# A change to a kernel

A Trainium2 kernel in raw Bass. Each change is traced through the code before it is run; then its result is given, and at the end why.

## The inputs

From the reference program:

~~~python
D_MODEL = 1024
BATCH = 1
SEQ = 1024
DEPTH = 1
HEAD_DIM = 64
MIX_WIDTH = D_MODEL
A_WIDTH = D_MODEL // 4
A_HEADS = A_WIDTH // HEAD_DIM
A_DK = HEAD_DIM
A_DV = HEAD_DIM
B_WIDTH = D_MODEL // 2
B_BLOCKS = B_WIDTH // HEAD_DIM
B_CONV = 4
LRU_C = 8.0
C_WIDTH = MIX_WIDTH - A_WIDTH - B_WIDTH
C_HEADS = C_WIDTH // HEAD_DIM
C_DV = HEAD_DIM
C_DK = C_DV // 2
C_GATE_RANK = 16
C_GATE_NORM = 16.0
CHUNK = 64
D_FF = 2688
FFN_CONV = 3
EPS = 1e-6
F_FLOOR = 1e-20
IN_SIZES = (A_HEADS * A_DK, A_HEADS * A_DK, A_HEADS * A_DV, A_HEADS * A_DV,
            B_WIDTH, B_WIDTH,
            C_HEADS * C_DK, C_HEADS * C_DK, C_WIDTH, C_WIDTH, C_GATE_RANK)
IN_SPLITS = tuple(int(s) for s in np.cumsum(IN_SIZES)[:-1])
IN_COLS = int(sum(IN_SIZES))
DEPTH_2 = 2
D_MIX = D_MODEL
DIFF_HEADS = D_MIX // 256
DIFF_QK_DIM = HEAD_DIM
DIFF_V_DIM = 2 * HEAD_DIM
DSA_HEADS = D_MIX // 256
DSA_DIM = HEAD_DIM
IDX_HEADS = D_MIX // 128
IDX_DIM = HEAD_DIM
FOX_HEADS = D_MIX // 256
def setup_inputs(seed=0):
    out = dict(first_inputs(seed))
    for name, value in second_inputs(seed + 1).items():
        if name != "x":
            out[name + "_2"] = value
    return out
def setup_inputs(seed=0):
    import zlib
    import numpy as np
    out = dict(_drawn_inputs(seed))
    spreads = {}
    factors = {'hgrn_norm': 3.836,
     'rg_b_a': 6.26,
     'rg_b_x': 4.231,
     'gla_b_gate': 4.09,
     'gla_norm': 3.833,
     'b_f_2': 64.0,
     'lam_q1_2': 4.803,
     'lam_k1_2': 7.592,
     'lam_q2_2': 3.426,
     'lam_k2_2': 3.443,
     'g_subln_2': 22.646}
    for name, (base, spread) in spreads.items():
        noise = np.random.default_rng([zlib.crc32(name.encode()), seed]).standard_normal(out[name].shape)
        drawn = base * np.exp(spread * noise) if base else spread * noise
        out[name] = jnp.asarray(drawn.astype(out[name].dtype))
    for name, factor in factors.items():
        out[name] = (out[name] * factor).astype(out[name].dtype)
    return out
~~~

## The kernel

This version passes the check below. Parts that the changes do not touch are left out, as marked.

~~~python
import math
from contextlib import ExitStack
import numpy as np
import concourse.bass as bass
from concourse import mybir
FP32 = mybir.dt.float32
FP32R = mybir.dt.float32r
BF16 = mybir.dt.bfloat16
INT32 = mybir.dt.int32
ACT = mybir.ActivationFunctionType
ALU = mybir.AluOpType
AX = mybir.AxisListType
P = 128
S = 1024
D = 1024
NT = S // P
KT = D // P
HALF = 512
# ... lines 19 to 34 left out
PASS_ROWS = [(0, 64), (0, 64), (0, 32), (64, 32)]
# ... lines 36 to 75 left out
class Kit:
    def __init__(self, nc, ctx):
        self.nc, self.ctx = nc, ctx
        self.psum = ctx.enter_context(nc.psum_tensor("psum", [P, 8, HALF], FP32))
# ... lines 80 to 103 left out
    def then(self, instruction):
        self(instruction)
        self.wait()
def sbuf(nc, stack, name, shape, dtype=FP32, side="left"):
    return stack.enter_context(nc.sbuf_tensor(name, shape, dtype, side=side))[(slice(None),) * len(shape)]
# ... lines 109 to 115 left out
def norm_stage(kit, tag, X, XT, ident, gain, bias=None, eps=EPS, keep=False, rest=None,
# ... lines 117 to 121 left out
    gain_in, squares, stats, root, rows, turned, copied, parted, dve_own = (
        kit.sem(f"{tag}_{n}") for n in ("gain_in", "squares", "stats", "root", "rows", "turned", "copied",
                                        "parted", "dve_own"))
    with ExitStack() as mem:
# ... lines 126 to 135 left out
        with nc.Block() as block:
            @block.sync
            def _(sp):
# ... lines 139 to 148 left out
                if store is not None:
                    for t in range(NT):
                        sp.wait_ge(rows, t + 1)
# ... lines 152 to 158 left out
            def _(act):
# ... lines 160 to 170 left out
                for t in range(NT):
                    act.wait_ge(turned, t + 1)
                    act.activation(XT[:, :, t * P:(t + 1) * P],
                                   kit.pair(t % 2).rearrange("p (k n) -> p k n", k=KT),
                                   ACT.Copy).then_inc(copied, 1)
            @block.vector
            def _(dve):
# ... lines 178 to 188 left out
                def norm(t):
# ... lines 190 to 192 left out
                    if layer:
# ... lines 194 to 196 left out
                        dve.tensor_tensor(out, out, B[:, :], ALU.add).then_inc(rows, 1)
                    else:
                        dve.scalar_tensor_tensor(out, X[:, t, :], inv[:, t:t + 1], G[:, :],
                                                 ALU.mult, ALU.mult).then_inc(rows, 1)
# ... lines 201 to 209 left out
            def _(pe):
                for t in range(NT):
                    src = X[:, t, :] if keep else H[:, t % 2, :]
                    pe.wait_ge(rows, t + 1)
# ... lines 214 to 232 left out
def product_stage(kit, tag, XT, rest, items, units, slots=8, rope=None, place=None, rot_place=None, turned_place=None,
# ... lines 234 to 249 left out
    with ExitStack() as mem:
# ... lines 251 to 261 left out
        with nc.Block() as block:
# ... lines 263 to 315 left out
            def _(act):
                own = Own(act, act_own)
                for n in range(len(ropes) + 1):
                    if n < len(ropes):
# ... lines 320 to 322 left out
                        for to in range(4):
                            dst, src = slice(32 * to, 32 * to + 32), slice(32 * (to ^ 1), 32 * (to ^ 1) + 32)
                            act.dma_start(partner[dst, n % turns, :], rot[src, n % turns, :]
                                          ).then_inc(swapped[n % turns], 16)
                    if 0 < n <= len(halves):
                        plain, high, _ = halves[n - 1]
                        act.wait_ge(taken_dve, n)
                        act.activation(high, plain, ACT.Copy).then_inc(high_done, 1)
                def round_on_act(i):
# ... lines 332 to 335 left out
                    act.activation(W1[:, i % PARTS, 0:width], W[:, i % slots, 0:width], ACT.Copy).then_inc(rounded, 1)
# ... lines 337 to 339 left out
                for n, u in enumerate(by_act):
# ... lines 341 to 356 left out
                for n, wide in enumerate(wides):
                    for t in range(NT):
# ... lines 359 to 362 left out
                        wide.take(act, kit.psum[:, t, 0:wide.width], t).then_inc(wide_taken, 1)
                for n, sem in enumerate(stored):
# ... lines 365 to 370 left out
            def _(pool):
                for i, (_, width) in enumerate(items):
# ... lines 373 to 391 left out
            def _(dve):
# ... lines 393 to 396 left out
                def add_partner(n, dst, split):
# ... lines 398 to 401 left out
                    for i, tile in enumerate(split):
                        half = slice(64 * i, 64 * i + 64)
                        last = dve.tensor_tensor(tile[half, :], dst[half, :], partner[half, n % turns, :], ALU.add)
                    last.then_inc(taken_dve, 1)
                for u in by_dve:
                    dve.wait_ge(products, u + 1)
                    out = kit.pair(u % n_pairs)
                    if units[u].by == "rope":
                        n = ropes.index(u)
                        dst, scale, split = units[u].take
# ... lines 412 to 415 left out
                        own(dve.scalar_tensor_tensor(dst, out, scale, cos, ALU.mult, ALU.mult))
                        if n >= turns:
                            dve.wait_ge(swapped[n % turns], 64 * (n // turns))
                        dve.scalar_tensor_tensor(rot[:, n % turns, :], out, scale, sin, ALU.mult,
# ... lines 420 to 430 left out
def copy_into(dst, rows=P, scale=1.0):
    width = dst.free_size()
    return lambda act, psum, own: act.activation(dst, psum[0:rows, 0:width], ACT.Copy, scale=scale)
def copy_parts(plain, high, scale):
    def take(act, psum, own):
        act.activation(plain, psum, ACT.Copy, scale=scale)
        return act.activation(high, psum, ACT.Copy, scale=scale)
    return take
def copy_into_dve(dst):
    width = dst.free_size()
    return lambda dve, psum, own: dve.tensor_copy(dst, psum[:, 0:width])
MIX_ORDER = [4, 5, 6, 7, 8, 9, 10, 11, 13, None, 2, 3, 12, 0, 1]
def mix_stage(kit, XT, rest, d, BX, BG, Q, K, AF, CLR, LF, VA, VC, also):
    nc = kit.nc
    NB, N_PAIRS, PARTS, SLOTS = 4, 3, 2, 2
    U, CLR_UNIT, ON_ACT = len(MIX_ORDER), 9, 12
    w_in = [kit.sem(f"mix_w_in{s}") for s in range(SLOTS)]
    (products, taken_act, taken_dve, split, rounded, bank_done, wide_taken, params, blocks, zeroed, ready, conv, gates,
     sig, decay, root, gelu, done, own_d, own_a, gp_params, low, gp_own, sg, lns, made, low_read, also_in) = (
        kit.sem(f"mix_{n}") for n in (
            "products", "taken_act", "taken_dve", "split", "rounded", "bank_done", "wide_taken", "params", "blocks",
            "zeroed", "ready", "conv", "gates", "sig", "decay", "root", "gelu", "done", "own_d", "own_a",
# ... lines 453 to 457 left out
    rows_of_half = lambda V: V.rearrange("p t n -> p (t n)").rearrange("p (j n) -> p j n", j=NB)
# ... lines 459 to 464 left out
    with ExitStack() as mem:
# ... lines 466 to 473 left out
        with nc.Block() as block:
            @block.sync
            def _(sp):
                for i, (src, width) in enumerate(items):
# ... lines 478 to 480 left out
                    if i == 1:
                        with nc.allow_non_contiguous_dma(reason="a few hundred per-channel parameters"):
                            for n, par_src in enumerate([d["rg_conv_w"][k] for k in range(4)]
# ... lines 484 to 486 left out
                            for n, g_src in enumerate((d["rg_w_a"], d["rg_w_x"])):
# ... lines 488 to 500 left out
            def _(pool):
                for i, (_, width) in enumerate(items):
# ... lines 503 to 511 left out
            def _(pe):
# ... lines 513 to 532 left out
                for u in range(U):
# ... lines 534 to 539 left out
                    for c in range(2):
                        at = slice(c * HALF, (c + 1) * HALF)
# ... lines 542 to 552 left out
                for n in range(2):
                    for k in range(KT):
                        i = U + n * KT + k
                        pe.wait_ge(split, i + 1)
                        for t in range(NT):
                            if k == 0 and n:
                                pe.wait_ge(wide_taken, t + 1)
                            at = slice(t * P, (t + 1) * P)
                            last = three_products(pe, kit.psum[:, t, 0:HALF], XT[:, k, at], rest[:, k, at],
# ... lines 562 to 567 left out
            def _(act):
                def take(u):
                    act.wait_ge(products, u + 1)
                    rows = 16 if u == CLR_UNIT else P
                    act.activation(dst[u], kit.pair(u % N_PAIRS)[0:rows, :], ACT.Copy).then_inc(taken_act, 1)
# ... lines 573 to 585 left out
                for j in range(NB):
                    act.activation(TH[j], R[:, j, :], ACT.Tanh, scale=tmp[:, 3, j:j + 1]).then_inc(own_a, 1)
                for j in range(NB):
                    act.wait_ge(conv, j + 1)
                    act.activation(A[:, j, :], R[:, j, :], ACT.Exp, scale=tmp[:, 4, j:j + 1]).then_inc(own_a, 1)
                    act.wait_ge(own_a, 2 + NB + j + 1)
                    act.activation(R[:, j, :], R[:, j, :], ACT.Exp, scale=tmp[:, 5, j:j + 1]).then_inc(decay, 1)
# ... lines 593 to 605 left out
                act.activation(AK[:, :, :], AF, ACT.Sigmoid, scale=-1.0).then_inc(sg, 1)
# ... lines 607 to 610 left out
                act.activation(E, E, ACT.Exp, scale=-1.0).then_inc(gp_own, 1)
# ... lines 612 to 617 left out
                for n, to in enumerate((VA, VC)):
                    if n:
                        act.wait_ge(low_read, 2)
                    for t in range(NT):
# ... lines 622 to 625 left out
                        act.activation(to[:, t, :], kit.psum[:, t, :], ACT.Copy).then_inc(wide_taken, 1)
            @block.vector
            def _(dve):
                own = Own(dve, own_d)
# ... lines 630 to 698 left out
                dve.sem_inc(low_read, 1)
# ... lines 700 to 702 left out
                dve.sem_inc(low_read, 1)
                dve.wait_ge(lns, 3)
                own(dve.tensor_tensor(LF[:, 0:2, :], LF[:, 0:2, :], AF, ALU.add))
                for u in range(ON_ACT + 1, U):
                    take(u)
                own.wait()
def gla_stage(kit, Q, K, LF, VA, VC, O, XT, X, spare, ident, level, heads, keep):
    nc = kit.nc
    NL = len(LEVELS)
    NP = len(PASS_ROWS)
# ... lines 713 to 722 stand in the diff
    rows_in = [[slice(first + h * dk, first + (h + 1) * dk) for h in range(2)] for first, dk in PASS_ROWS]
    def prep_at(p, c):
        if c < 3:
            return (2 * tile_of[p] + 1, c) if p == 0 or tile_of[p - 1] != tile_of[p] else None
        if CH <= c < CH + 3:
            return (2 * tile_of[p + 1], c - CH) if p + 1 < NP and tile_of[p + 1] != tile_of[p] else None
        return None
    def freed(u):
        p, half = pass_of[u // 2], u % 2
        return NT * (p - 1) + CH * (half + 1) if p else 0
    def levels_of(part):
        return ((0, 1), (2, 3), (4, 5, 6))[part]
    def spread_at(p, c):
        if p == 2 and CH <= c < CH + 3:
            return 6, c - CH
# ... lines 738 to 740 left out
    def weight_count(r):
        n = r % N_R + 1
        return N_Z * (r // N_R) + (n if n < TAIL else n + 1) + 1
    CLEARED = (0, 1, 4, 5, 6, 7)
    with ExitStack() as mem:
        KW = XT[:, 0:NL, :]
        C = XT[:, NL, :]
        QW = flat[:, 0:NL * S].rearrange("p (n c h m) -> p n c h m", n=NL, c=NT, h=2)
        QK = flat[:, NL * S:]
        Z = spare.rearrange("p a n -> p (a n)").rearrange("p (z n) -> p z n", z=4)
        QE = sbuf(nc, mem, "gla_QE", [P, S])
        KL = sbuf(nc, mem, "gla_KL", [P, S])
        EL = sbuf(nc, mem, "gla_EL", [P, NT])
        NR = sbuf(nc, mem, "gla_NR", [P, NT])
# ... lines 755 to 760 stand in the diff
        with nc.Block() as block:
            @block.gpsimd
            def _(pool):
                pool.memset(keep, 1.0).then_inc(kept, 1)
                pool.wait_ge(kept, 1)
                pool.memset(keep.rearrange("p (c n) -> p c n", n=P)[:, :, 0:1], 0.0).then_inc(kept, 1)
                pool.wait_ge(kept, 2)
                n = 0
                for v in CLEARED:
                    p, half = v // 2, v % 2
                    if p:
                        pool.wait_ge(out_done, NT * (p - 1) + CH * (half + 1))
                    stale = (slice(64, P), slice(0, 64)), (), (slice(32, 64), slice(64, P)), (slice(0, 32), slice(32, 64))
                    at = slice(CH * half, CH * (half + 1))
                    for h, r in enumerate(stale[p]):
# ... lines 776 to 780 left out
            def _(dve):
                own = Own(dve, own_d)
                own(dve.memset(SC, 0.0))
                own(dve.memset(ST, 0.0))
                own.wait()
                dve.wait_ge(kept, 2)
                def refer(u, n):
# ... lines 788 to 791 left out
                    if r >= 4:
                        dve.wait_ge(weights, weight_count(r - 4))
                    dve.tensor_tensor(z, c3, ref, ALU.subtract).then_inc(refs, 1)
                def weigh(u, n):
                    g, b = u // 2, LEVELS[n]
                    dve.wait_ge(weights, N_Z * u + (n if n < TAIL else n + 1) + 1)
# ... lines 798 to 800 left out
                    up, down = slice(b, 2 * b), slice(0, b)
                    dve.tensor_tensor(w3[:, :, up], w3[:, :, up], q3[:, :, up], ALU.mult).then_inc(lifted, 1)
                    own(dve.tensor_tensor(w3[:, :, down], w3[:, :, down], k3[:, :, down], ALU.mult))
                def prep(u, part):
                    g = u // 2
                    if part == 0:
                        if freed(u):
                            dve.wait_ge(out_done, freed(u))
# ... lines 809 to 811 left out
                        dve.tensor_scalar(NR[:, CH * (u % 2):CH * (u % 2 + 1)].unsqueeze(2), mid, -1.0, None,
# ... lines 813 to 815 left out
                    elif part == 1:
# ... lines 817 to 821 left out
                    for n in levels_of(part):
                        weigh(u, n)
                    if part == 1:
                        own(dve.tensor_tensor(half_of(QK, u), half_of(Q[:, g, :], u), half_of(K[:, g, :], u), ALU.mult))
                    elif part == 2:
                        own(dve.tensor_tensor(half_of(QE, u), half_of(QE, u), half_of(Q[:, g, :], u), ALU.mult))
                        own(dve.tensor_tensor(half_of(KL, u), half_of(KL, u), half_of(K[:, g, :], u), ALU.mult))
                        own.wait()
                        dve.sem_inc(mixed, 1)
                def place(step):
                    dve.wait_ge(scored, step + 1)
                    if step >= 2:
                        dve.wait_ge(out_done, step - 1)
                    bank = kit.pair(step % 2)
                    first = own.n
                    for n in range(NL + 1):
                        if n >= 2:
                            own.wait(first + n - 1)
                        o = SC[:, step % 2, n % 2]
                        if n == 0:
                            own(dve.copy_predicated(o, DM.unsqueeze(1).to_broadcast([P, 2, P]),
                                                    bank[:, NL * P:NL * P + 2].unsqueeze(2).to_broadcast([P, 2, P])))
                        elif n == 1:
                            own(dve.tensor_copy(o[0:64, :, 64:P], bank[0:64, 0:P].rearrange("p (h m) -> p h m", h=2)))
                        else:
                            b = LEVELS[n - 1]
                            own(dve.copy_predicated(
                                o.rearrange("p h (m w) -> p h m w", w=2 * b)[:, :, :, b:2 * b],
                                LM[:, (n - 1) * 64:n * 64].rearrange("p (m w) -> p m w", w=b)
                                .unsqueeze(1).to_broadcast([P, 2, 64 // b, b]),
                                bank[:, (n - 1) * P:n * P].rearrange("p (h m w) -> p h m w", h=2, w=b)))
                    own.wait()
                    dve.sem_inc(placed, 1)
# ... lines 855 to 881 stand in the diff
            def _(act):
                def bend_first(u):
                    act.wait_ge(cums, u + 1)
                    c3 = half_of(C, u).rearrange("p (m w) -> p m w", w=P)
                    w3 = half_of(KW[:, 0, :], u).rearrange("p (m w) -> p m w", w=P)
                    for m in range(CH):
                        c = CH * (u % 2) + m
                        act.activation(w3[:, m, 64:P], c3[:, m, 64:P], ACT.Exp, bias=NR[:, c:c + 1])
                        last = act.activation(w3[:, m, 0:64], c3[:, m, 0:64], ACT.Exp, scale=-1.0, bias=c3[:, m, 63:64])
                    last.then_inc(weights, 1)
                def bend_state(u):
                    c3 = half_of(C, u).rearrange("p (m w) -> p m w", w=P)
                    k3 = half_of(KL, u).rearrange("p (m w) -> p m w", w=P)
                    act.activation(half_of(QE, u), half_of(C, u), ACT.Exp)
                    act.activation(EL[:, CH * (u % 2):CH * (u % 2 + 1)].unsqueeze(2), c3[:, :, P - 1:P], ACT.Exp)
                    for m in range(CH):
                        last = act.activation(k3[:, m, :], c3[:, m, :], ACT.Exp, scale=-1.0, bias=c3[:, m, P - 1:P])
                    last.then_inc(weights, 1)
                def bend(u, n):
# ... lines 901 to 905 left out
                    act.activation(w[:, :, 0:b], z[:, :, 0:b], ACT.Exp, scale=-1.0).then_inc(weights, 1)
                def part_heads(v, n):
# ... lines 908 to 911 left out
                    w4 = half_of(KW[:, n, :], v).rearrange("p (c m w) -> p c m w", c=CH, w=2 * b)
                    for h, r in enumerate(rows_in[p]):
                        last = act.activation(QW[r, n, CH * half:CH * (half + 1), h, :]
                                              .rearrange("p c (m w) -> p c m w", w=b), w4[r, :, :, b:2 * b], ACT.Copy)
                    last.then_inc(spread, 1)
                def prep(u, part):
                    if part == 0:
                        bend_first(u)
                        bend(u, 1)
                        bend(u, 2)
                    elif part == 1:
                        bend(u, 3)
                        bend(u, 4)
                        bend_state(u)
                    else:
                        bend(u, 5)
                        bend(u, 6)
                    for n in levels_of(part):
                        part_heads(u, n)
# ... lines 931 to 950 stand in the diff
                                part_heads(v, n)
            @block.tensor
            def _(pe):
                def scores(p, c):
                    step = NT * p + c
                    if step >= 2:
                        pe.wait_ge(placed, step - 1)
                    at = slice(c * P, (c + 1) * P)
                    bank = kit.pair(step % 2)
                    pe.wait_ge(mixed, min(2 * p + c // CH, 5) + 1)
                    pe.wait_ge(spread, NL * (2 * p + c // CH + 1))
# ... lines 962 to 967 left out
                def keys(u):
# ... lines 969 to 971 left out
                    for n in range(CH):
                        m = CH * (u % 2) + n
                        last = pe.transpose(kit.psum[:, 4 + u % 2, n * P:(n + 1) * P], KL[:, m * P:(m + 1) * P], ident)
                    last.then_inc(kt_done, 1)
                pe.wait_ge(weights, N_Z - 2)
                spin(kit, pe, 3, 4)
                keys(0)
                scores(0, 0)
                for p in range(NP):
                    V, v_at = (VA, P * p) if p < 2 else (VC, P * (p - 2))
                    for c in range(NT):
                        step = NT * p + c
                        if c % CH == 0:
# ... lines 985 to 998 stand in the diff
                            keys(2 * tile_of[p + 1])
                        if step + 1 < NT * NP:
                            scores(*divmod(step + 1, NT))
                        pe.wait_ge(placed, step + 1)
# ... lines 1003 to 1010 stand in the diff
    also_in = kit.sem(f"{tag}_also_in")
    gain_in, sq, root, gated, sums, rows, turned, copied, own_d = (
        kit.sem(f"{tag}_{n}") for n in ("gain_in", "sq", "root", "gated", "sums", "rows", "turned", "copied",
                                        "own_d"))
    W = heads * width
    with ExitStack() as mem:
        G = sbuf(nc, mem, f"{tag}_G", [P, W])
        SQ = sbuf(nc, mem, f"{tag}_SQ", [P, 2, W])
        ss = sbuf(nc, mem, f"{tag}_ss", [P, NT, heads])
        eps_col = sbuf(nc, mem, f"{tag}_eps", [P, 1])
        with nc.Block() as block:
# ... lines 1022 to 1032 left out
            def _(act):
# ... lines 1034 to 1038 left out
                act.activation(ss, ss, ACT.Sqrt, scale=1.0 / width, bias=eps_col).then_inc(root, 1)
# ... lines 1040 to 1042 left out
                for t in range(NT):
                    act.wait_ge(turned, t + 1)
                    for n, (_, dst) in enumerate(copies):
                        ins = act.activation(dst[:, t * P:(t + 1) * P],
                                             kit.pair(t % 2)[:, n * P:(n + 1) * P], ACT.Copy)
                    ins.then_inc(copied, 1)
            @block.vector
            def _(dve):
                own = Own(dve, own_d)
# ... lines 1052 to 1054 left out
                if scale is not None:
                    own.then(dve.tensor_scalar(G, G, scale, None, ALU.mult))
# ... lines 1057 to 1064 left out
                for t in range(NT):
# ... lines 1066 to 1069 left out
                    for n, (at, w, gate) in enumerate(parts):
                        ins = dve.tensor_tensor(O[:, t, at:at + w], O[:, t, at:at + w], gate[:, t, :], ALU.mult)
                    ins.then_inc(rows, 1)
            @block.tensor
            def _(pe):
                for t in range(NT):
                    pe.wait_ge(rows, t + 1)
                    if t >= 2:
                        pe.wait_ge(copied, t - 1)
                    for n, (c, _) in enumerate(copies):
                        last = pe.transpose(kit.pair(t % 2)[:, n * P:(n + 1) * P],
                                            O[:, t, c * P:(c + 1) * P], ident)
                    last.then_inc(turned, 1)
def residual_stage(kit, tag, tiles, w_view, X, alpha, chunk):
# ... lines 1084 to 1088 left out
    with ExitStack() as mem:
        W = sbuf(nc, mem, f"{tag}_W", [P, 2, K, chunk])
        with nc.Block() as block:
# ... lines 1092 to 1099 left out
            def _(pe):
                spin(kit, pe, 0, 5)
                for c in range(n_chunks):
                    pe.wait_ge(w_in[c % 2], 16 * (c // 2 + 1))
                    for t in range(NT):
# ... lines 1105 to 1107 left out
                        for k in range(K):
                            last = pe.matmul(kit.psum[:, n % 8, 0:chunk], tiles[k][:, t * P:(t + 1) * P],
# ... lines 1110 to 1112 left out
            def _(dve):
                for n in range(n_chunks * NT):
# ... lines 1115 to 1117 left out
                    dve.scalar_tensor_tensor(x, x, alpha, kit.psum[:, n % 8, 0:chunk], ALU.mult, ALU.add
                                             ).then_inc(added, 1)
def ffn_stage(kit, XT, REST, X, d):
# ... lines 1121 to 1127 left out
    params, padded, split, rounded, used, banks, gate_out, conv, gelu, val_out, parts, added, own_d = (
        kit.sem(f"ffn_{n}") for n in ("params", "padded", "split", "rounded", "used", "banks", "gate_out", "conv",
                                      "gelu", "val_out", "parts", "added", "own_d"))
# ... lines 1131 to 1134 left out
    with ExitStack() as mem:
# ... lines 1136 to 1143 left out
        with nc.Block() as block:
# ... lines 1145 to 1158 left out
            def _(pool):
                pool.sem_inc(split, SPLIT_CREDIT)
                with pool.Fori(0, GROUPS) as g:
                    for i in range(ITEMS):
# ... lines 1163 to 1165 left out
                        pool.sem_inc(begun, 1)
# ... lines 1167 to 1170 left out
            def _(pe):
                def wait_weights(g, i):
                    pe.wait_ge(split, ITEMS * g + (i + 1 + SPLIT_CREDIT))
                def product(g, i, pair):
                    wait_weights(g, i)
                    w1, w2 = (a[:, i % SLOTS, :].rearrange("p (k m) -> p k m", k=KT) for a in (W1, W2))
                    for c in range(2):
                        for k in range(KT):
                            at = slice(c * HALF, (c + 1) * HALF)
# ... lines 1180 to 1182 left out
                pe.sem_inc(used, USED_CREDIT)
                with pe.Fori(0, GROUPS) as g:
# ... lines 1185 to 1194 left out
                    for c in range(2):
                        for j in range(GROUP):
# ... lines 1197 to 1200 left out
                            for n, t in enumerate((0, 1, 2, 3, 6, 7, 4, 5)):
# ... lines 1202 to 1205 left out
                                at = slice(t * P, (t + 1) * P)
                                last = three_products(pe, kit.psum[:, t, :], PR1[:, j, at], PR2[:, j, at],
# ... lines 1208 to 1213 left out
            def _(act):
# ... lines 1215 to 1218 left out
                with act.Fori(0, GROUPS) as g:
                    for j in range(GROUP):
                        act.wait_ge(used, ITEMS * g + (2 * j + 1 + USED_CREDIT))
                        act.wait_ge(conv, GROUP * g + (j - 1 + CONV_CREDIT + (j == 0)))
                        act.activation(G[:, j % 2, 2:2 + S], kit.pair(j % 2), ACT.Copy).then_inc(gate_out, 1)
# ... lines 1224 to 1227 left out
            def _(dve):
# ... lines 1229 to 1247 left out
                dve.sem_inc(conv, CONV_CREDIT)
                dve.sem_inc(parts, PARTS_CREDIT)
                dve.sem_inc(added, ADDED_CREDIT)
                with dve.Fori(0, GROUPS) as g:
                    own = Own(dve, own_d, 3 * GROUP * g)
# ... lines 1253 to 1259 left out
                    for c in range(2):
                        for n, t in enumerate((0, 1, 2, 3, 6, 7, 4, 5)):
# ... lines 1262 to 1266 left out
                            dve.tensor_tensor(x, x, kit.psum[:, t, :], ALU.add).then_inc(added, 1)
def first_block(kit, ctx, residual, C, d):
    nc = kit.nc
    ident = C("ident")
# ... lines 1271 to 1273 left out
    with ExitStack() as mem:
        X = sbuf(nc, mem, "X_in", [P, NT, D])
        norm_stage(kit, "mixnorm", X, H1, ident, d["norm_mix"], rest=H2, load=d["x"])
    mix = ExitStack()
    with mix:
# ... lines 1279 to 1282 left out
        VA = sbuf(nc, gla, "VA", [P, NT, 512])
        VC = sbuf(nc, gla, "VC", [P, NT, 512])
# ... lines 1285 to 1299 left out
        gla_stage(kit, Q, K, LF, VA, VC, OM, XT, X, AF, ident, level, heads, keep)
        OT = XT
        head_norm_stage(kit, "hn", OM, [(0, 256, VA[:, :, 256:512]), (256, 256, VC[:, :, 256:512])], 8, 64,
                        [(d["hgrn_norm"], 256), (d["gla_norm"], 256)], EPS,
                        [(n, OT[:, n, :]) for n in range(4)], ident,
# ... lines 1305 to 1309 left out
    kit.free_at = nc.sbuf_base
    H1 = sbuf(nc, ctx, "H1", [P, KT, S], FP32R)
    H2 = sbuf(nc, ctx, "H2", [P, KT, S], FP32R)
    norm_stage(kit, "ffnnorm", X, H1, ident, d["norm_ffn"], rest=H2)
# ... lines 1314 to 1318 left out
def index_stage(kit, IQ, VS, IS, AM, causal, prepare):
    nc = kit.nc
    scored, bent, added, done, own_d = (kit.sem(f"ix_{n}") for n in ("scored", "bent", "added", "done", "own_d"))
    H = 8
    SLOTS = 4
    with ExitStack() as mem:
        R = sbuf(nc, mem, "ix_R", [P, SLOTS, S])
        with nc.Block() as block:
# ... lines 1327 to 1351 left out
            def _(dve):
                own = Own(dve, own_d)
# ... lines 1354 to 1371 left out
class TopK:
    ON_ACT = (2, 4, 6)
    ON_DVE = (3, 5, 7)
    def __init__(self, kit, mem, IS, AM, MB, B, R, causal):
        nc = kit.nc
        self.IS, self.AM, self.MB, self.B, self.R, self.causal = IS, AM, MB, B, R, causal
        self.own_d, self.act_mid, self.act_count = (kit.sem(f"tk_{n}") for n in ("own_d", "act_mid", "act_count"))
        N = 3
        small = lambda n, shape, dtype=FP32: sbuf(nc, mem, f"tk_{n}", shape, dtype)
        self.last, self.left = (small(n, [P, N]) for n in ("last", "left"))
# ... lines 1382 to 1386 left out
    def keys(self, t):
        return slice(keys_at(t), keys_at(t) + P * (t + 1))
    def count_on_act(self, act, upto):
        for i in range(self.rounds, upto):
            act.wait_ge(self.act_mid, i + 1)
            for n, t in enumerate(self.ON_ACT):
                last = act.activation(self.MB[:, self.keys(t)], self.IS[:, self.keys(t)], ACT.Sign,
                                      scale=-1.0, bias=self.mid[:, 3 + n:4 + n], accum_out=self.cnt[:, 3 + n:4 + n])
# ... lines 1395 to 1400 left out
        own = Own(dve, self.own_d)
# ... lines 1402 to 1434 left out
        B, R, last, left = self.B, self.R, self.last, self.left
# ... lines 1436 to 1462 left out
        for step, (a, b) in enumerate(((0, 0), (0, 1), (1, 0))):
# ... lines 1464 to 1474 left out
def attend_stage(kit, tag, q, k, v, O, out_at, room, ident, identb, mask, masked_all, decay=None, beside=None,
                 v_at=lambda h: 0, prepare=None):
# ... lines 1477 to 1480 left out
    rows = [t for t, p in jobs for m in range(2)]
    groups = blocks_of(rows)
    scored, greatest, exped, turned, taken_a, taken_v, summed, out, own_d, aside = (
# ... lines 1484 to 1493 left out
    with ExitStack() as mem:
# ... lines 1495 to 1499 left out
        with nc.Block() as block:
# ... lines 1501 to 1559 left out
            def take_group(eng, g, sem, copy):
# ... lines 1561 to 1564 left out
                copy(PT[:, i % 2, b0:b1, :].rearrange("p b n -> p (b n)"),
                     kit.psum[:, 4 + g % 2, 0:(b1 - b0) * P]).then_inc(sem, 1)
# ... lines 1567 to 1622 left out
def diff_stage(kit, tag, heads, Q, K, v, O, identb, causalb, ident, minus_lam):
# ... lines 1624 to 1628 left out
    scored, greatest, exped, ready, turned, taken_a, taken_v, summed, out, own_d = (
# ... lines 1630 to 1651 left out
    with ExitStack() as mem:
# ... lines 1653 to 1657 left out
        with nc.Block() as block:
# ... lines 1659 to 1696 left out
            def take_group(eng, g, sem, copy):
# ... lines 1698 to 1701 left out
                copy(PT[:, j % 2, b0:b1, :].rearrange("p b n -> p (b n)"),
                     kit.psum[:, 6, 0:(b1 - b0) * P]).then_inc(sem, 1)
            @block.scalar
            def _(act):
                def result(j):
# ... lines 1707 to 1709 left out
                    act.activation(O[:, t, h * P:(h + 1) * P], kit.psum[:, 7, 0:P], ACT.Copy,
                                   scale=inv[:, j, 0:1]).then_inc(out, 1)
# ... lines 1712 to 1755 left out
class Prepare:
    def __init__(self, kit, mem, l, LAM, VS, FB, ident, d):
        nc = kit.nc
        self.nc, self.l, self.LAM, self.VS, self.FB, self.ident, self.d = nc, l, LAM, VS, FB, ident, d
        self.params, self.ff, self.exps, self.own_d, self.own_a, self.turned, self.bent, self.read = (
            kit.sem(f"pr_{n}") for n in ("params", "ff", "exps", "own_d", "own_a", "turned", "bent", "read"))
# ... lines 1762 to 1768 left out
        self.E, self.part = holes[0:4, 0:4, :], holes[0:4, 4:6, :].bitcast(BF16)
# ... lines 1770 to 1785 left out
    def log(self, act):
        act.wait_ge(self.bent, 1)
        act.activation(self.E, self.E, ACT.Exp, scale=-1.0).then_inc(self.own_a, 1)
# ... lines 1789 to 1793 left out
        own = self.own = Own(dve, self.own_d)
# ... lines 1795 to 1800 left out
    def step(self, dve, n):
        own, FF, E, part = self.own, self.FF, self.E, self.part
# ... lines 1803 to 1823 left out
        own, LAM, dots, init = self.own, self.LAM, self.dots, self.init
# ... lines 1825 to 1828 left out
def finish_stage(kit, tag, OD, OS, GATE, w_out, XD, XT, REST, g_subln, keep_scale, ln_g, ln_b, ident):
# ... lines 1830 to 1837 left out
    (gain_in, rows_in, sq, summed, ready, root, inverse, scaled, turned, mixed, mix_high, mix_low, w_high, w_low_pool,
     w_low_dve, products, stats, ln_root, rows, ln_turned, copied, parted, own_d) = (kit.sem(f"{tag}_{n}") for n in (
# ... lines 1840 to 1849 left out
    with ExitStack() as mem:
# ... lines 1851 to 1866 left out
        with nc.Block() as block:
            @block.sync
            def _(sp):
                def gates(t):
                    sp.dma_start(GT[:, t % 2], GATE[:, :, t * P:(t + 1) * P]).then_inc(gate_in[t % 2], 16)
                def store(t):
                    sp.wait_ge(rows, part_of(t, ends(t)[-2]) + 1)
# ... lines 1874 to 1881 left out
                sp.dma_start(G, bcast(ln_g)).then_inc(rows_in, 16)
                sp.dma_start(B, bcast(ln_b)).then_inc(rows_in, 16)
# ... lines 1884 to 1898 left out
                for n, sem in enumerate(stored):
                    sp.wait_ge(sem, 16 * len(range(n, NT, XS)))
            @block.scalar
            def _(act):
# ... lines 1903 to 1908 left out
                act.activation(ss, ss, ACT.Sqrt, scale=1.0 / P, bias=eps[:, 0:1]).then_inc(root, 1)
# ... lines 1910 to 1915 left out
                def weights(c):
                    act.wait_ge(w_in[c], 16)
                    for half in range(2):
                        act.activation(w_part(W1, c, half), w_part(W, c, half), ACT.Copy).then_inc(w_high, 1)
                def mix(t):
                    act.wait_ge(mixed, t + 1)
                    act.activation(XM1[:, t % 2], XM[:, t % 2], ACT.Copy).then_inc(mix_high, 1)
# ... lines 1923 to 1942 left out
            def _(pool):
                def weights(c):
# ... lines 1945 to 1957 left out
            def _(dve):
# ... lines 1959 to 1969 left out
                def gate(t):
                    dve.wait_ge(gate_in[t % 2], 16 * (t // 2 + 1))
                    dve.wait_ge(turned, t + 1)
                    psum = kit.pair(0).rearrange("p (k n) -> p k n", k=KT)
# ... lines 1974 to 1979 left out
                def weights(c):
# ... lines 1981 to 1983 left out
                def part(t):
# ... lines 1985 to 1993 left out
                dve.wait_ge(rows_in, 32)
                for t in range(NT):
# ... lines 1996 to 2011 left out
                    for a, e in zip(ends(t), ends(t)[1:]):
                        own.then(dve.scalar_tensor_tensor(x[:, a:e], x[:, a:e], mv[:, t, 0:1], G[:, a:e],
                                                          ALU.subtract, ALU.mult))
                        dve.scalar_tensor_tensor(x[:, a:e], x[:, a:e], inv[:, t:t + 1], B[:, a:e],
                                                 ALU.mult, ALU.add).then_inc(rows, 1)
# ... lines 2017 to 2019 left out
            def _(pe):
# ... lines 2021 to 2029 left out
                def turn_norm(t):
                    for a, e in zip(ends(t), ends(t)[1:]):
                        n = part_of(t, a)
                        pe.wait_ge(rows, n + 1)
# ... lines 2034 to 2043 left out
                for t in range(NT):
# ... lines 2045 to 2047 left out
                    if t >= 2:
                        pe.wait_ge(rows, t - 1)
# ... lines 2050 to 2064 left out
def layer(kit, l, XD, XT, REST, C, LAM, OM, GATE, half_size, d):
    nc = kit.nc
    ident, causal = C("ident"), C("causal")
# ... lines 2068 to 2074 left out
    with attn:
# ... lines 2076 to 2105 left out
        with ExitStack() as mem:
# ... lines 2107 to 2113 left out
            units += [Unit(P, "act",
                           lambda act, psum, own, m=m: act.activation(staged[m % 2], psum, ACT.Silu),
# ... lines 2116 to 2157 left out
def second_block(kit, X, residual, XD, XT, REST, C, d):
    nc = kit.nc
    with ExitStack() as mem:
# ... lines 2161 to 2166 left out
        def halve(pool):
            pool.tensor_copy(identb, C("ident")).then_inc(set_once, 1)
# ... lines 2169 to 2179 left out
        kit = Kit(nc, ctx)
# ... lines 2181 to 2184 left out
        kit.spin = CONST
# ... lines 2186 to 2242 left out
~~~

## The check

Each version is built for the chip and then run in the instruction-level simulator with its race detector on. The run must end, and the outputs must be finite and agree with the reference within bounds. A version can fail by a data race, a semaphore race, a deadlock, NaN or inf, wrong values, a read of memory that it has not written, or a refusal by the build. The simulator fills memory that was never written with NaN and refuses most reads of bytes that still belong to an earlier tile.

## Change 1, to the kernel above

~~~diff
--- before.py
+++ after.py
@@ -713,10 +713,10 @@
     CH = NT // 2
     N_Z, N_R, TAIL = NL + 1, NL - 1, 5
     cums, refs, weights, lifted, spread, cleared, mixed, kept, kt_done, kt_taken, scored, placed, out_done, out_taken, \
-        upd_done, upd_taken, own_d, state_set = (
+        upd_done, upd_taken, own_d, state_set, fading = (
             kit.sem(f"gla_{n}") for n in ("cums", "refs", "weights", "lifted", "spread", "cleared", "mixed", "kept",
                                           "kt_done", "kt_taken", "scored", "placed", "out_done", "out_taken",
-                                          "upd_done", "upd_taken", "own_d", "state_set"))
+                                          "upd_done", "upd_taken", "own_d", "state_set", "fading"))
     tile_of = [0, 1, 2, 2]
     pass_of = [0, 1, 2]
     flat = X.rearrange("p t n -> p (t n)")
@@ -755,6 +755,7 @@
         KLT = sbuf(nc, mem, "gla_KLT", [P, S])
         SC = sbuf(nc, mem, "gla_SC", [P, 2, 2, 2, P])
         ST = sbuf(nc, mem, "gla_ST", [P, 2, P])
+        FADE = sbuf(nc, mem, "gla_FADE", [P, 2, P])
         LM, DM = level.bitcast(INT32), ident.bitcast(INT32)
         def half_of(ap, u):
             return ap[:, u % 2 * HALF:(u % 2 + 1) * HALF]
@@ -855,27 +856,11 @@
                 for part in range(3):
                     prep(0, part)
                 for p in range(NP):
-                    rows = rows_in[p]
-                    if p:
-                        dve.wait_ge(out_done, NT * p - 1)
-                        own.then(dve.memset(ST[:, 0, :], 0.0))
-                    dve.sem_inc(state_set, 1)
                     for c in range(NT):
-                        step = NT * p + c
-                        place(step)
-                        if c < NT - 1:
-                            if step:
-                                dve.wait_ge(out_done, step)
-                            if p >= 2 and c == 0:
-                                own.then(dve.memset(ST[:, 1, :], 0.0))
-                            dve.wait_ge(upd_done, step + 1)
-                            for h, r in enumerate(rows):
-                                v = slice(h * 64, (h + 1) * 64)
-                                last = dve.scalar_tensor_tensor(
-                                    ST[r, (c + 1) % 2, v], ST[r, c % 2, v], EL[r, c:c + 1],
-                                    kit.psum[r, 7, v], ALU.mult, ALU.add)
-                            last.then_inc(upd_taken, 1)
-                            dve.wait_ge(upd_taken, (NT - 1) * p + c + 1)
+                        place(NT * p + c)
+                        if p >= 2 and c == 0:
+                            dve.wait_ge(out_done, NT * p)
+                            dve.memset(ST, 0.0).then_inc(state_set, 1)
                         if prep_at(p, c):
                             prep(*prep_at(p, c))
             @block.scalar
@@ -931,20 +916,39 @@
                 def keys_turned(u):
                     act.wait_ge(kt_done, u + 1)
                     act.activation(half_of(KLT, u), kit.psum[:, 4 + u % 2, :], ACT.Copy).then_inc(kt_taken, 1)
+                def fade(p, c):
+                    n = (NT - 2) * p + c - 1
+                    if n >= 2:
+                        act.wait_ge(upd_done, (NT - 1) * ((n - 2) // (NT - 2)) + (n - 2) % (NT - 2) + 2)
+                    act.wait_ge(weights, N_Z * (2 * tile_of[p] + c // CH) + TAIL + 1)
+                    act.activation(FADE[:, n % 2, :], ident, ACT.Copy, scale=EL[:, c:c + 1]).then_inc(fading, 1)
+                def carry(p, c):
+                    act.wait_ge(upd_done, (NT - 1) * p + c + 1)
+                    if p >= 2 and c == 0:
+                        act.wait_ge(state_set, p - 1)
+                    if NT * p + c:
+                        act.wait_ge(out_done, NT * p + c)
+                    for h, r in enumerate(rows_in[p]):
+                        v = slice(h * 64, (h + 1) * 64)
+                        last = act.activation(ST[r, (c + 1) % 2, v], kit.psum[r, 7, v], ACT.Copy)
+                    last.then_inc(upd_taken, 1)
                 for part in range(3):
                     prep(0, part)
                 keys_turned(0)
                 for p in range(NP):
                     for c in range(NT):
                         step = NT * p + c
+                        if c < NT - 1:
+                            if c:
+                                fade(p, c)
+                            carry(p, c)
+                        if c % CH == CH - 1 and prep_at(p, c - 1):
+                            keys_turned(prep_at(p, c - 1)[0])
                         act.wait_ge(out_done, step + 1)
                         act.activation(O[:, c, P * p:P * (p + 1)], kit.psum[:, 6, 0:P], ACT.Copy
                                        ).then_inc(out_taken, 1)
                         if prep_at(p, c):
                             prep(*prep_at(p, c))
-                            u, part = prep_at(p, c)
-                            if part == 2:
-                                keys_turned(u)
                         if spread_at(p, c):
                             v, part = spread_at(p, c)
                             for n in levels_of(part):
@@ -985,14 +989,18 @@
                             pe.wait_ge(kt_taken, 2 * tile_of[p] + c // CH + 1)
                         if (NT - 1) * p + c:
                             pe.wait_ge(upd_taken, (NT - 1) * p + c)
-                        pe.matmul(kit.psum[:, 7, 0:P], KLT[:, c * P:(c + 1) * P], V[:, c, v_at:v_at + P],
-                                  start=True, stop=True).then_inc(upd_done, 1)
+                        if c < NT - 1:
+                            if c:
+                                n = (NT - 2) * p + c - 1
+                                pe.wait_ge(fading, n + 1)
+                                pe.matmul(kit.psum[:, 7, 0:P], FADE[:, n % 2, :], ST[:, c % 2, :], start=True, stop=False)
+                            pe.matmul(kit.psum[:, 7, 0:P], KLT[:, c * P:(c + 1) * P], V[:, c, v_at:v_at + P],
+                                      start=c == 0, stop=True).then_inc(upd_done, 1)
                         if step:
                             pe.wait_ge(out_taken, step)
-                        if c == 0:
-                            pe.wait_ge(state_set, p + 1)
-                        pe.matmul(kit.psum[:, 6, 0:P], QE[:, c * P:(c + 1) * P], ST[:, c % 2, :],
-                                  start=True, stop=False)
+                        if c:
+                            pe.matmul(kit.psum[:, 6, 0:P], QE[:, c * P:(c + 1) * P], ST[:, c % 2, :],
+                                      start=True, stop=False)
                         if c == CH - 1 and p < 3:
                             keys(2 * tile_of[p] + 1)
                         if c == NT - 1 and p < 2:
@@ -1003,8 +1011,8 @@
                         for h in range(2):
                             for n in range(2):
                                 last = pe.matmul(kit.psum[:, 6, h * 64:(h + 1) * 64], SC[:, step % 2, n, h, :],
-                                                 V[:, c, v_at + h * 64:v_at + (h + 1) * 64], start=False,
-                                                 stop=h == 1 and n == 1)
+                                                 V[:, c, v_at + h * 64:v_at + (h + 1) * 64],
+                                                 start=c == 0 and n == 0, stop=n == 1 if c == 0 else h == 1 and n == 1)
                         last.then_inc(out_done, 1)
 def head_norm_stage(kit, tag, O, parts, heads, width, gains, eps, copies, ident, scale=None, silu=True, also=()):
     nc = kit.nc
~~~

### Trace

**Step 1. Hunks in order.**
- Hunk 1: adds semaphore `fading`; 19 targets and 19 names.
- Hunk 2: adds `FADE` [128, 2, 128] fp32, 1 KiB per partition.
- Hunk 3 (DVE): drops the state update and its waits on `upd_done` and `out_done`; `ST` is now cleared whole at c == 0 of passes 2 and 3, with `state_set`.
- Hunk 4 (ACT): adds `fade` (reads `EL` and `ident`, writes `FADE`), adds `carry` (bank 7 to `ST`), and moves `keys_turned` from after prep part 2 to c = 3 and c = 7.
- Hunk 5 (PE): the update runs only for c < 7, with a `FADE` x `ST` product ahead of it in bank 7; at c == 0 the QE product is gone.
- Hunk 6 (PE): start/stop flags of the SC products in bank 6.

**Step 2. Is the arithmetic the same?** The old rule was new ST = ST * EL[r, c] + psum7. `FADE` is `ident` scaled per partition by `EL[:, c:c + 1]`, hence diagonal. A matmul computes lhsT.T @ rhs, so bank 7 gets EL * ST with `start=True`, and KLT.T @ V is added with `start=c == 0`, False for c = 1..6. At c = 0 the update alone starts, which equals a zero state. `carry` copies only the blocks `ST[r, ., v]`. Other blocks of bank 7 hold cross-head values that nobody reads. All operands named here are fp32 in SBUF with output in PSUM. A Copy with a `[128,1]` scale already occurs (`scale=inv[:, j, 0:1]`).

**Step 3. Are the off-diagonal parts of `ST` zero?** QE @ ST uses all 128 rows. Passes 0 and 1 share rows 0:64 and 64:128, and the initial `own(dve.memset(ST, 0.0))` covers the rest. In pass 1, `carry(1,0)` overwrites slot 1 and `carry(1,1)` slot 0, so stale values of pass 0 vanish before use, because c = 0 reads no state. Pass 2 uses rows 0:32 and 32:64, pass 3 rows 64:96 and 96:128; both get the full memset. The values stay right.

**Step 4. Is the memset ordered?** For p = 2, DVE waits `out_done` 16. That follows PE's step 15, whose `wait_ge(upd_taken, 14)` follows `carry(1,6)`, the last ACT write; every PE read of pass 1 also comes before `out_done` 16. `carry(2,0)` waits `state_set` 1, `carry(3,0)` waits 2. PE first reads `ST` again at (2,1) after `upd_taken` 15, which lies behind that carry. The first memset: `own.wait()` precedes DVE's `mixed`, PE's `scores(0,0)` waits on `mixed`, and `carry(0,0)` waits on a later PE matmul. No gap is left.

**Step 5. Slot reuse in `ST`.** `carry(p,c)` writes slot (c+1)%2. Its previous readers are step c-1's FADE and QE products. `wait_ge(out_done, NT * p + c)` covers both: at (0,1) it waits 1, at (1,3) 11, at (3,6) 30. At (1,0) slot 1 was read by step 7, covered by 8. PE's reads at c wait for `upd_taken` 7p + c: at (0,1) 1, at (1,4) 11, at (3,7) 28, which is the total of 4 x 7.

**Step 6. `FADE` counts.** n = 6p + c - 1, with c in 1..6. Slot n%2 was last read by product n-2. At (0,3), n = 2: wait 7*0 + 0 + 2 = 2; that product was at c = 1, after which upd_done is 2. At (1,1), n = 6: n-2 = 4, wait 6, product at c = 5, count 6. At (1,3), n = 8: n-2 = 6, wait 7 + 0 + 2 = 9, product at (1,1), count 7 + 2 = 9. At (3,6), n = 23: n-2 = 21, wait 21 + 3 + 2 = 26, product at (3,4), count 21 + 5 = 26. PE's `fading` wait n + 1 agrees.

**Step 7. Is `EL` written and visible?** Weights per u increment in the order first, 1, 2, 3, 4, state, 5, 6, so `bend_state` is the sixth; N_Z = 8, TAIL + 1 = 6. `fade(p,c)` waits 8u + 6 with u = 2*tile + c//4. For (0,4), u = 1: 14, reached in ACT's prep at c = 1. For pass 3, u = 4 and 5 again, and `prep_at` returns None in pass 3 and in the second half of pass 2, so `EL` is intact. Overwrites: columns 0..3 are rewritten at c = 5, after `fade(p,3)`; columns 4..7 at c = 1 of the next pass. These are reads then writes on ACT's own queue, and a wait lies between them: after each `fade(p,c)`, `carry(p,c)` waits `upd_done`, which PE raises only behind its `fading` wait for that fade.

**Step 8. Bank 7.** PE writes it, ACT reads it. Each write at c waits `upd_taken` 7p + c; each carry waits `upd_done` 7p + c + 1. There is no increment at c = 7, and all counts use seven per pass. Other PE work during a carry is in banks 6, 4/5 and 0 to 3.

**Step 9. Bank 6 flags.** At c = 0: h = 0, n = 0 starts, n = 1 adds; h = 1, n = 0 starts again in the same bank. Could that wipe head 0? The PSUM page of the Trainium skill says a start clears bits, not data, over the bank. Columns 0:64 are complete by then (`stop=n == 1`), and nothing more is added there. Columns 64:128 then accumulate from their own start. At c > 0 the QE product starts all 128 columns and the four SC products add. The preceding `out_taken` wait remains. The sums hold.

**Step 10. Do the engines deadlock?** At (p,c) PE waits upd_taken (carry of c-1), then fading (ACT, before its carry), then updates; ACT's carry follows. At c = 3 ACT does fade, carry, then `keys_turned`, while PE issues `keys` after update and QE; its `mixed` comes from DVE's prep at c = 2, fed by ACT's prep at c = 2. The old place of `keys_turned`, at the end of c = 2, would have blocked `fade(p,3)`; the move avoids that. At c = 7 for p = 0 and 1, `prep_at(p,6)` gives u = 2*tile_of[p+1], matching PE's `keys`. For p = 2, c = 7 gives None and PE issues none; c = 3 gives u = 5 and PE issues `keys(5)`. For p = 3 neither does. PE's kt_taken wait at (p,4), 2*tile + 2, is met by c = 3; at the next (p,0), by c = 7. `carry(2,0)` needs DVE's `place(16)` and out_done 16; PE issued `scores(2,0)` at step 15 and finishes that step on `placed` 16, so DVE proceeds. No cycle appears.

**Step 11. What did the removed DVE waits protect?** DVE's prep overwrites C, KW, QK, QE and KL halves. `freed(u)` remains: u = 2 waits 4, u = 3 waits 8, u = 4 waits 12, u = 5 waits 16, covering the PE readers of the old half. KL: ACT's `bend_state(u)` comes after `keys_turned(u-2)`, for example (0,7) for u = 2 against (1,5) for u = 4. KLT writes follow `kt_done`, which PE raises after its older KLT reads. `place` keeps its own `out_done` wait for SC.

**Step 12. Space and hidden lines.** `FADE` grows SBUF by 1 KiB; the total cannot be formed. The semaphore total and the bodies of `keys` and `Kit` are left out.

**Step 13. Forecast.** No fault was found. The riskiest new access is `carry` writing `ST` beside DVE's memset and PE's reads; `act.wait_ge(state_set, p - 1)` with `act.wait_ge(out_done, NT * p + c)` closes it. A remaining risk is space or semaphores in unseen totals. The version is expected to pass.

Verdict before the run: it passes the check (chance of passing: 88 in 100).

### Result

The version passed the check. It also gave the right result on a Trainium2 chip.

## Why change 1 passed

A near version deadlocked:

~~~text
DeadlockException: Deadlock detected!
simulate(): machine quiescent with 26 timeline(s) still parked — deadlock:
  Core 0: PE waits for ACT, ACT waits for PE.
  The program has branches, so an instruction said to be still to come may never run.
  Core 0: PE is stuck at I-3630 (Matmult, kernel.py:997): gla_fading (Sem168) is 2 and must be >= 3. ACT I-3013 (Activation, kernel.py:924) would add 1, but comes 2 instructions after I-3010, where ACT is stuck; 21 more instructions would add to it.
  Core 0: ACT is stuck at I-3010 (Activation, k
~~~

From that version to this one:

~~~diff
--- before.py
+++ after.py
@@ -943,4 +943,6 @@
                                 fade(p, c)
                             carry(p, c)
+                        if c % CH == CH - 1 and prep_at(p, c - 1):
+                            keys_turned(prep_at(p, c - 1)[0])
                         act.wait_ge(out_done, step + 1)
                         act.activation(O[:, c, P * p:P * (p + 1)], kit.psum[:, 6, 0:P], ACT.Copy
@@ -948,7 +950,4 @@
                         if prep_at(p, c):
                             prep(*prep_at(p, c))
-                            u, part = prep_at(p, c)
-                            if part == 2:
-                                keys_turned(u)
                         if spread_at(p, c):
                             v, part = spread_at(p, c)
~~~

The tightest spot is c == 3 of pass 0. PE's `pe.wait_ge(fading, n + 1)` there has n = 2, so it needs 3; only later in that step does PE issue `keys(2 * tile_of[p] + 1)`, which raises `kt_done`. ACT must therefore run `fade(p, c)` for c = 3 before it waits in `keys_turned`. The line `if c % CH == CH - 1 and prep_at(p, c - 1):`, placed after `fade` and `carry`, ensures this.

The near version called `keys_turned(u)` at the end of c = 2. Its message fits: PE's Matmult lacks `gla_fading`, which is 2 and must be 3, and I-3013, the third fade, comes behind stuck I-3010. Of 4 x 6 = 24 fades, 2 were done and 1 is I-3013, leaving the 21 reported. I-3010 is likely `keys_turned(1)` waiting for `kt_done` 2; the printed message breaks off before saying so.

In the kernel before the change the early call was safe, because DVE updated `ST` and PE's update needed nothing later from ACT.

The deciding rule is that ACT runs in order, so a blocked wait holds everything behind it. The skill's PSUM page calls ScalarE's queue strict FIFO, and the message shows the effect.

The trace in hindsight. The forecast was right. Step 10 decided it: "The old place of `keys_turned`, at the end of c = 2, would have blocked `fade(p,3)`" is the near version's fault.

The recount agrees for the `FADE` waits 2, 6, 9 and 26, the `EL` wait 14, the `ST` waits 1, 11 and 30, and the `upd_taken` total 28.

Step 10's claim that `keys` depends on `mixed` rested on left-out lines. The pass settles step 12's doubts about space and the semaphore total. Step 13 named the `ST` accesses as the riskiest; their waits do close, but the placement found in step 10 was the narrower point.

To carry over. When work moves onto an in-order engine that also waits for another engine's later step, check at the step where both meet that the new producer is issued before that wait. Here that is `fade` before `keys_turned` at c == 3.
